# A change to a kernel

A Trainium2 kernel in Tile. Each change is traced through the code before it is run; then its result is given, and at the end why.

## The inputs

From the reference program:

~~~python
D_MODEL = 2048
BATCH = 1
SEQ = 256
DEPTH = 1
SSM_HEAD_DIM = 64
SSM_HEADS = D_MODEL // SSM_HEAD_DIM
D_SSM = SSM_HEADS * SSM_HEAD_DIM
SSM_GROUPS = 8
HEADS_PER_GROUP = SSM_HEADS // SSM_GROUPS
D_STATE = 128
CONV_WIDTH = 4
SSD_CHUNK = 128
D_XBC = D_SSM + 2 * SSM_GROUPS * D_STATE
ATT_HEAD_DIM = 128
ATT_HEADS = D_MODEL // ATT_HEAD_DIM
D_ATT = ATT_HEADS * ATT_HEAD_DIM
DILATION_PAIRS = ((128, 1), (512, 4), (2048, 16))
ATT_BLOCK = 128
D_MIX = D_SSM + D_ATT
IN_SPLITS = (D_SSM,
             D_SSM + D_XBC,
             D_SSM + D_XBC + SSM_HEADS,
             D_SSM + D_XBC + SSM_HEADS + D_ATT,
             D_SSM + D_XBC + SSM_HEADS + 2 * D_ATT)
D_IN_PROJ = D_SSM + D_XBC + SSM_HEADS + 3 * D_ATT
D_FF = 4 * D_MODEL
EPS = 1e-6
kernel_name = "hymba_ssd_dilated_swa_sqrelu"
_drawn_inputs = setup_inputs
def setup_inputs(seed: int = 0) -> dict:
    key = jax.random.key(seed)
    ks = jax.random.split(key, 16)
    L = DEPTH
    def gain(k, n):
        return 1.0 + 0.1 * jax.random.normal(k, (L, n), jnp.float32)
    dt0 = jnp.exp(jax.random.uniform(ks[5], (L, SSM_HEADS), jnp.float32,
                                     math.log(1e-3), math.log(1e-1)))
    dt_bias = dt0 + jnp.log(-jnp.expm1(-dt0))
    return {
        "x": jax.random.normal(ks[0], (BATCH, SEQ, D_MODEL), jnp.float32),
        "norm_mix_pre": gain(ks[1], D_MODEL),
        "w_in": jax.random.normal(ks[2], (L, D_MODEL, D_IN_PROJ), jnp.float32) * D_MODEL ** -0.5,
        "conv_w": jax.random.normal(ks[3], (L, CONV_WIDTH, D_XBC), jnp.float32) * CONV_WIDTH ** -0.5,
        "conv_b": 0.01 * jax.random.normal(ks[4], (L, D_XBC), jnp.float32),
        "dt_bias": dt_bias,
        "a_log": jnp.log(jax.random.uniform(ks[6], (L, SSM_HEADS), jnp.float32, 1.0, 16.0)),
        "d_skip": gain(ks[7], SSM_HEADS),
        "ssm_norm_w": gain(ks[8], D_SSM),
        "w_out": jax.random.normal(ks[9], (L, D_MIX, D_MODEL), jnp.float32) * D_MIX ** -0.5,
        "norm_mix_post": gain(ks[10], D_MODEL),
        "norm_mlp_pre": gain(ks[11], D_MODEL),
        "w_up": jax.random.normal(ks[12], (L, D_MODEL, D_FF), jnp.float32) * D_MODEL ** -0.5,
        "w_down": jax.random.normal(ks[13], (L, D_FF, D_MODEL), jnp.float32) * D_FF ** -0.5,
        "norm_mlp_post": gain(ks[14], D_MODEL),
    }
def setup_inputs(seed=0):
    import zlib
    import numpy as np
    out = dict(_drawn_inputs(seed))
    spreads = {}
    factors = {'conv_b': 5.587}
    for name, (base, spread) in spreads.items():
        noise = np.random.default_rng([zlib.crc32(name.encode()), seed]).standard_normal(out[name].shape)
        drawn = base * np.exp(spread * noise) if base else spread * noise
        out[name] = __import__('jax').numpy.asarray(drawn.astype(out[name].dtype))
    for name, factor in factors.items():
        out[name] = (out[name] * factor).astype(out[name].dtype)
    return out
~~~

## The kernel

This version passes the check below. Parts that the changes do not touch are left out, as marked.

~~~python
from collections import deque
from contextlib import ExitStack
import numpy as np
import concourse.bass as bass
import concourse.tile as tile
from concourse import mybir
from concourse._compat import with_exitstack
F32 = mybir.dt.float32
F32R = mybir.dt.float32r
BF16 = mybir.dt.bfloat16
AF = mybir.ActivationFunctionType
ALU = mybir.AluOpType
P = 128
S = 256
D = 2048
NT = S // P
NK = D // P
DSSM = 2048
NG = 8
HPG = 4
HD = 64
NST = 128
NH = 16
DH = 128
DFF = 8192
EPS = 1e-6
COL_Z = 0
COL_X = DSSM
COL_B = COL_X + DSSM
COL_C = COL_B + NG * NST
COL_DT = COL_C + NG * NST
COL_Q = COL_DT + 32
COL_K = COL_Q + NH * DH
COL_V = COL_K + NH * DH
NB = 512
KB = 2
MASKED = -1.0e30
PAIRS = ((128, 1), (512, 4), (2048, 16))
AHEAD = 1_000_000
BUFS = 5
EARLY = 5
LATE = 3
WARM = 6
STAY = 4
EIGHT = 8
FINE = 4
# ... lines 47 to 53 left out
    def ln_count(q, k):
        d = q[:, None] - k[None, :]
        n = sum(((d >= 0) & (d <= w) & (d % r == 0)).astype(np.int64) for w, r in PAIRS)
        return np.where(n > 0, np.log(np.maximum(n, 1)), MASKED)
# ... lines 58 to 61 left out
def hymba_layer(ctx: ExitStack, tc: tile.TileContext, x, norm_mix_pre, w_in, conv_w, conv_b, dt_bias, a_log,
# ... lines 63 to 65 left out
    w_in, w_out, w_up, w_down = w_in[0], w_out[0], w_up[0], w_down[0]
    xt = x[0].rearrange("(t p) d -> p t d", p=P)
    ot = out[0].rearrange("(t p) d -> p t d", p=P)
    cp = ctx.enter_context(tc.tile_pool(name="cp", bufs=1))
    edge = ctx.enter_context(tc.tile_pool(name="edge", bufs=1, side="right"))
    edge.tile([P, 120], F32, name="edge_r")
    wp = ctx.enter_context(tc.tile_pool(name="wp", bufs=1))
    pacc = ctx.enter_context(tc.tile_pool(name="pacc", bufs=6, space=bass.MemoryType.PSUM))
    psm = ctx.enter_context(tc.tile_pool(name="psm", bufs=2, space=bass.MemoryType.PSUM))
    dram = ctx.enter_context(tc.tile_pool(name="dram", bufs=1, space=bass.MemoryType.DRAM))
    qp = ctx.enter_context(tc.tile_pool(name="qp", bufs=NK // 4))
    ma = ctx.enter_context(tc.tile_pool(name="ma", bufs=4))
    us = []
    def quad(shape, dtype=F32R):
        return qp.tile(shape, dtype, name="q", tag="q")
    def oct_(pool, shape, dtype=F32R):
        return pool.tile(shape, dtype, name="m", tag="m")
    def new_u():
        us[:] = [quad([P, 4, 2, S]) for _ in range(NK // 4)]
    def u(k):
        return us[k // 4][:, k % 4]
    new_u()
    mix = [tuple(oct_(ma, [P, EIGHT, S]) for _ in range(2)) for _ in range(2)]
    def part(k):
        return *mix[k // EIGHT], k % EIGHT
    cst = cp.tile([P, consts.shape[1]], F32, name="cst")
# ... lines 92 to 96 left out
    ones = cp.tile([P, P], F32, name="ones")
    half = cp.tile([P, 16], F32, name="half")
    cp.tile([P, 80], F32, name="edge_l")
    def bank():
        return pacc.tile([P, NB], F32, name="acc")
    def psmall():
        return psm.tile([P, NB], F32, name="ps")
    def rsqrt_mean(dst, sums, n):
        m = cp.tile(list(sums.shape), F32, name="rm", bufs=2)
        nc.vector.tensor_scalar(m, sums, 1.0 / n, EPS, op0=ALU.mult, op1=ALU.add)
        nc.gpsimd.tensor_tensor(dst, m, half[:, :sums.shape[1]], op=ALU.pow)
    def split(hi, lo, src, scale=None):
        if scale is None:
            return (nc.scalar.activation(hi, src, AF.Copy),
                    nc.vector.tensor_tensor(lo, src, hi.bitcast(F32), op=ALU.subtract))
        return (nc.scalar.activation(hi, src, AF.Copy, scale=scale),
                nc.vector.scalar_tensor_tensor(lo, src, scale, hi.bitcast(F32), op0=ALU.mult, op1=ALU.subtract))
    def fetch(src, k0, c0, step=KB, into=None):
        raw = wp.tile([P, KB, NB], F32, name="raw", bufs=4) if into is None else into
        for j in range(0, KB, step):
            rs = slice((k0 + j) * P, (k0 + j + step) * P)
            nc.sync.dma_start(raw[:, j:j + step], src[rs, c0:c0 + NB].rearrange("(k p) n -> p k n", p=P))
        return raw
    def parts():
        return [wp.tile([P, KB, NB], F32R, name=n, bufs=BUFS) for n in ("hi", "lo")]
    behind = []
    def weights(src, k0, c0, fetch=fetch):
        with tc.high_priority(offset=AHEAD):
            raw = fetch(src, k0, c0)
            hi, lo = parts()
            with ExitStack() as order:
                while behind:
                    order.enter_context(tc.issue_after(behind.pop().ins))
                split(hi, lo, raw)
        return hi, lo
    waiting = deque()
    def pump(n=1):
        for _ in range(n):
            if waiting:
                work = waiting.popleft()
                if next(work, work) is not work:
                    waiting.append(work)
    def drain():
        while waiting:
            pump()
    def row_tiles(src, c0, ks, acc, acts, first=True, last=True, lag=0, at_end=None, pumps=1, fetch=fetch):
        held = {}
        n = len(ks)
        for i in range(n + lag):
# ... lines 146 to 160 left out
            pump(pumps)
    def gemm_tokens(src, c0, acts, nk, lag=0, at_end=None, pumps=1):
        acc = [bank() for _ in range(NT)]
        row_tiles(src, c0, range(nk // KB), acc, acts, True, True, lag, at_end, pumps)
        return acc
    def features():
        return [bank().rearrange("p (b s) -> p b s", b=2) for _ in range(4)]
    def products(acc, hi, lo, k0, order):
        for f, j in order:
            nc.tensor.matmul(acc[f], hi[:, j, f * P:(f + 1) * P], u(k0 + j), start=k0 + j == 0, stop=False,
                             skip_group_check=True)
        for f, j in order:
            nc.tensor.matmul(acc[f][:, 0], lo[:, j, f * P:(f + 1) * P], u(k0 + j)[:, 0], start=False,
                             stop=k0 + j == NK - 1, skip_group_check=True)
    def gemm_features(src, c0):
        acc = features()
        for k0 in range(0, NK, KB):
            hi, lo = weights(src, k0, c0)
            edges = k0 in (0, NK - KB)
            for fs in [(f,) for f in range(4)] if edges else [range(4)]:
                products(acc, hi, lo, k0, [(f, j) for f in fs for j in range(KB)])
            pump()
        return acc
    def added(dst, acc):
        with tc.high_priority(offset=AHEAD):
            for f, a in enumerate(acc):
                nc.scalar.activation(dst[:, f], a[:, 1], AF.Copy)
                nc.vector.tensor_tensor(dst[:, f], a[:, 0], dst[:, f], op=ALU.add)
    def act_u(k):
        t = us[k // 4]
        return t[:, :, 0], t[:, :, 1], k % 4
    sq1 = cp.tile([P, NT, 4], F32, name="sq1")
    rstd = cp.tile([P, NT], F32, name="rstd")
    par = cp.tile([P, P], F32, name="par")
    cw = cp.tile([P, 4, 32], F32, name="cw")
    bias_b = cp.tile([P, 32], F32, name="bias_b")
    a_b = cp.tile([P, 32], F32, name="a_b")
    skip_b = cp.tile([P, 32], F32, name="skip_b")
# ... lines 199 to 202 left out
    xp = xp_.enter_context(tc.tile_pool(name="xp", bufs=1, side="right", reuse_waits="tile"))
    xs0 = xp.tile([P, NT, D], F32, name="xs0")
    pre = xp.tile([16, P], F32, name="pre")
    rows = xp.tile([64, P], F32, name="rows")
    crow = xp.tile([P, P], F32, name="crow")
    def warm(n):
        p = psmall()
        for _ in range(n):
            nc.tensor.matmul(p[:, 0:P], ones, ones, start=True, stop=True)
    def load_x(k0):
        cs = slice(k0 * P, (k0 + KB) * P)
        nc.sync.dma_start(xs0[:, :, cs], xt[:, :, cs])
    def load_parameters():
        for r, src in enumerate((norm_mlp_pre, ssm_norm_w)):
            nc.sync.dma_start(rows[16 * r:16 * r + 16], src[0].rearrange("(k p) -> k p", p=P))
        nc.sync.dma_start(rows[32:64], conv_b[0].rearrange("(k p) -> k p", p=P))
        nc.sync.dma_start(crow, conv_w[0].rearrange("w (k p) -> (w k) p", p=P))
        nc.sync.dma_start(cst[:, P:], consts[:, P:])
        for dst, src in ((bias_b, dt_bias), (a_b, a_log), (skip_b, d_skip)):
            nc.sync.dma_start(dst, src[0].partition_broadcast(P))
    def turn_parameters():
        q = psmall()
        nc.tensor.transpose(q[:, 0:64], rows, ident[0:64, 0:64])
        nc.tensor.transpose(q[:, P:2 * P], crow, ident)
        nc.vector.tensor_copy(par[:, 16:80], q[:, 0:64])
        nc.vector.tensor_copy(cw.rearrange("p a b -> p (a b)"), q[:, P:2 * P])
    spare = [bank() for _ in range(2)]
    def turn_x(k0):
        q = [psmall() for _ in range(KB)] if k0 % (2 * KB) else spare
        for f in range(KB):
            for t in range(NT):
                ks = slice((k0 + f) * P, (k0 + f + 1) * P)
                nc.tensor.transpose(q[f][:, t * P:(t + 1) * P], xs0[:, t, ks], ident)
        return q
    def split_x(k0, q, f):
        return split(u(k0 + f)[:, 0], u(k0 + f)[:, 1], q[f][:, :S], w_pre[:, k0 + f:k0 + f + 1])
    def squares(i):
        c, t = divmod(i, NT)
        junk = xp.tile([P, NB], BF16, name="junk", bufs=2)
        nc.scalar.activation(junk, xs0[:, t, c * NB:(c + 1) * NB], AF.Square, accum_out=sq1[:, t, c:c + 1])
    def first_block():
        acc = features()
        raws = {}
        def load(k0):
            raws[k0] = fetch(w_in, k0, COL_B, step=1 if k0 < FINE else KB)
        def part(k0, hi, lo, js):
            split(hi[:, js], lo[:, js], raws[k0][:, js])
# ... lines 250 to 286 left out
    with tc.high_priority(offset=2 * AHEAD), tc.manual_schedule():
# ... lines 288 to 295 left out
    sq = cp.tile([P, NT], F32, name="sq")
    nc.vector.tensor_reduce(sq, sq1, axis=mybir.AxisListType.X, op=ALU.add)
    rsqrt_mean(rstd, sq, D)
    def over_partitions(dst, col):
        p = psmall()
        for t in range(NT):
            dg = cp.tile([P, P], F32, name="dg", bufs=2)
            nc.vector.tensor_scalar(dg, ident, col[:, t:t + 1], None, op0=ALU.mult)
            nc.tensor.matmul(p[:, t * P:(t + 1) * P], ones, dg, start=True, stop=True)
        nc.vector.tensor_copy(dst, p[:, :S])
    rbc = cp.tile([P, S], F32, name="rbc")
    over_partitions(rbc, rstd)
    rbq = cp.tile([P, S], F32, name="rbq")
    nc.vector.tensor_scalar(rbq, rbc, DH ** -0.5, None, op0=ALU.mult)
    mid = ExitStack()
    mp = mid.enter_context(tc.tile_pool(name="mp", bufs=1))
    ssd = ExitStack()
    sp1 = ssd.enter_context(tc.tile_pool(name="sp1", bufs=1, side="right", reuse_waits="tile"))
    dt = cp.tile([P, NT, 32], F32, name="dt")
    dA = cp.tile([P, NT, 32], F32, name="dA")
    acs = cp.tile([P, NT, 32], F32, name="acs")
    eacs = cp.tile([P, 32], F32, name="eacs")
    toend = cp.tile([P, 32], F32, name="toend")
    acs_d = dram.tile([32, S], F32, name="acs_d")
    def steps():
        raw = sp1.tile([P, NK, 32], F32, name="raw_dt")
        nc.scalar.dma_start(raw, w_in[:, COL_DT:COL_DT + 32].rearrange("(k p) n -> p k n", p=P))
        wdt = sp1.tile([P, NK, 64], F32R, name="wdt")
        split(wdt[:, :, 0:32], wdt[:, :, 32:64], raw)
        yield
        yield
        acc = psmall()
        for k in range(NK):
            nc.tensor.matmul(acc[:64, :S], wdt[:, k], u(k)[:, 0], start=k == 0, stop=False)
            nc.tensor.matmul(acc[:64, :S], wdt[:, k], u(k)[:, 1], start=False, stop=k == NK - 1)
        both = sp1.tile([64, S], F32, name="both")
        nc.vector.tensor_copy(both, acc[:64, :S])
        yield
        p = psmall()
        for t in range(NT):
            nc.tensor.matmul(p[:, t * 32:(t + 1) * 32], both[:, t * P:(t + 1) * P], two[:64], start=True, stop=True)
        y = sp1.tile([P, NT, 32], F32, name="dt_y")
        for t in range(NT):
            nc.vector.scalar_tensor_tensor(y[:, t], p[:, t * 32:(t + 1) * 32], rstd[:, t:t + 1], bias_b,
                                           op0=ALU.mult, op1=ALU.add)
        e = sp1.tile([P, NT, 32], F32, name="dt_e")
        nc.vector.scalar_tensor_tensor(e, y, -1.0, y, op0=ALU.mult, op1=ALU.min)
        nc.scalar.activation(e, e, AF.Exp)
        r = sp1.tile([P, NT, 32], F32, name="dt_r")
        nc.vector.tensor_scalar(r, e, 2.0, None, op0=ALU.add)
        nc.vector.reciprocal(r, r)
        s = sp1.tile([P, NT, 32], F32, name="dt_s")
        nc.vector.tensor_mul(s, e, r)
        q = sp1.tile([P, NT, 32], F32, name="dt_q")
        nc.vector.tensor_mul(q, s, s)
        h = sp1.tile([P, NT, 32], F32, name="dt_h")
# ... lines 352 to 356 left out
        ea = sp1.tile([P, 32], F32, name="dt_a")
# ... lines 358 to 364 left out
        for t in range(NT):
            nc.tensor.matmul(p[:, t * 32:(t + 1) * 32], triu, dA[:, t], start=True, stop=True)
        nc.tensor.matmul(p[:, 64:96], ones, dA[:, 0], start=True, stop=True)
        nc.vector.tensor_copy(acs.rearrange("p t h -> p (t h)"), p[:, 0:64])
        nc.scalar.activation(eacs, acs[:, 1], AF.Exp)
# ... lines 370 to 372 left out
        for t in range(NT):
            nc.tensor.matmul(p[:32, t * P:(t + 1) * P], dA[:, t], triu, start=True, stop=True)
        rowed = sp1.tile([32, S], F32, name="rowed")
        nc.vector.tensor_copy(rowed, p[:32, :S])
        nc.scalar.dma_start(acs_d, rowed)
    def conv_block(c0, ft0, acc=None):
        acc = acc or gemm_features(w_in, c0)
        dst = mp.tile([P, 4, S], F32, name="cT", bufs=5)
        for b in range(2):
            added(dst[:, 2 * b:2 * b + 2], acc[2 * b:2 * b + 2])
        for b in range(2):
            pad = sp1.tile([P, 2, S + 3], F32, name="pad", bufs=2)
            nc.gpsimd.memset(pad[:, :, 0:3], 0.0)
            nc.vector.tensor_tensor(pad[:, :, 3:], dst[:, 2 * b:2 * b + 2], rbc[:, None, :].to_broadcast([P, 2, S]),
                                    op=ALU.mult)
            for f in range(2):
                ft = ft0 + 2 * b + f
                d = dst[:, 2 * b + f]
                nc.vector.tensor_scalar(d, pad[:, f, 3:], cw[:, 3, ft:ft + 1], None, op0=ALU.mult)
                for w in (2, 1, 0):
                    nc.vector.scalar_tensor_tensor(d, pad[:, f, w:w + S], cw[:, w, ft:ft + 1], d,
                                                   op0=ALU.mult, op1=ALU.add)
                nc.scalar.activation(d, d, AF.Silu, bias=cb[:, ft:ft + 1])
        return dst
    def gate_block(c0):
        acc = gemm_tokens(w_in, c0, act_u, NK)
        dst = mp.tile([P, NT, NB], F32, name="tk", bufs=3)
        for t in range(NT):
            nc.scalar.activation(dst[:, t], acc[t], AF.Silu, scale=rstd[:, t:t + 1])
        return dst
    def ssd_group(sp, g, bT, cT, xT, z):
        hs = slice(HPG * g, HPG * (g + 1))
        bc = sp.tile([P, HPG, S], F32, name="bc")
        nc.scalar.dma_start(bc, acs_d[hs].partition_broadcast(P))
        p = psmall()
        for c in range(NT):
            cs = slice(c * P, (c + 1) * P)
            nc.tensor.matmul(p[:, cs], bT[:, cs], cT[:, cs], start=True, stop=True)
        nc.tensor.transpose(p[:, S:S + P], bT[:, 0:P], ident)
        cbm = sp.tile([P, NT, P], F32, name="cbm")
        nc.vector.tensor_tensor(cbm, p[:, :S].rearrange("p (c i) -> p c i", c=NT),
                                triu[:, None, :].to_broadcast([P, NT, P]), op=ALU.mult)
        bn = sp.tile([P, P], F32, name="bn")
        nc.vector.tensor_copy(bn, p[:, S:S + P])
# ... lines 417 to 420 left out
        xs = sp.tile([P, NT, HPG, HD], F32, name="xs")
        nc.scalar.activation(xs.rearrange("p c r d -> p c (r d)"), p, AF.Copy)
        xdt = sp.tile([P, NT, HPG, HD], F32, name="xdt")
        for c in range(NT):
            nc.vector.tensor_tensor(xdt[:, c], xs[:, c], dt[:, c, hs, None].to_broadcast([P, HPG, HD]), op=ALU.mult)
        xdd = sp.tile([P, HPG, HD], F32, name="xdd")
        nc.gpsimd.tensor_tensor(xdd, xdt[:, 0], toend[:, hs, None].to_broadcast([P, HPG, HD]), op=ALU.mult)
        for c in range(NT):
            nc.gpsimd.tensor_tensor(xs[:, c], xs[:, c], skip_b[:, hs, None].to_broadcast([P, HPG, HD]), op=ALU.mult)
        yield
        for c in range(NT):
            m = bc[:, :, c * P:(c + 1) * P]
            for r in range(HPG):
                h = HPG * g + r
                nc.vector.tensor_scalar(m[:, r], m[:, r], acs[:, c, h:h + 1], 0.0, op0=ALU.subtract, op1=ALU.min)
            nc.scalar.activation(m, m, AF.Exp)
            nc.vector.tensor_tensor(m, m, cbm[:, c, None, :].to_broadcast([P, HPG, P]), op=ALU.mult)
        p = psmall()
        nc.tensor.matmul(p[:, :S], bn, xdd.rearrange("p r d -> p (r d)"), start=True, stop=True)
        st = sp.tile([P, HPG * HD], F32, name="st")
        nc.vector.tensor_copy(st, p[:, :S])
        yield
        nc.tensor.matmul(p[:, S:], cT[:, P:], st, start=True, stop=True)
        yo = sp.tile([P, HPG, HD], F32, name="yo")
        nc.vector.tensor_tensor(yo, p[:, S:].rearrange("p (r d) -> p r d", r=HPG),
                                eacs[:, hs, None].to_broadcast([P, HPG, HD]), op=ALU.mult)
        nc.gpsimd.tensor_tensor(xs[:, 1], xs[:, 1], yo, op=ALU.add)
        p = psmall().rearrange("p (c r d) -> p c r d", c=NT, r=HPG)
        for c in range(NT):
            for r in range(HPG):
                nc.tensor.matmul(p[:, c, r], bc[:, r, c * P:(c + 1) * P], xdt[:, c, r], start=True, stop=True)
        yg = sp.tile([P, NT, HPG * HD], F32, name="yg")
        nc.vector.tensor_tensor(yg, p.rearrange("p c r d -> p c (r d)"), xs.rearrange("p c r d -> p c (r d)"),
                                op=ALU.add)
        nc.vector.tensor_tensor(yg, yg, z, op=ALU.mult)
        gs = sp.tile([P, NT], F32, name="gs")
        for c in range(NT):
            junk = sp.tile([P, HPG * HD], BF16, name="gj")
            nc.scalar.activation(junk, yg[:, c], AF.Square, accum_out=gs[:, c:c + 1])
        gr = sp.tile([P, NT], F32, name="gr")
# ... lines 461 to 474 left out
    sp = ssd.enter_context(tc.tile_pool(name="sp", bufs=2, side="right", reuse_waits="tile"))
    for hb in range(2):
        bT = conv_block(COL_B + hb * NB, 16 + 4 * hb, first if hb == 0 else None)
        if hb == 0:
            waiting.append(steps())
# ... lines 480 to 487 left out
    def attention(ap, h, qT, kT, v):
        s = psmall()
        nc.tensor.matmul(s[:, 0:P], qT[:, 0:P], kT[:, 0:P], start=True, stop=True)
        nc.tensor.matmul(s[:, P:3 * P], qT[:, P:], kT, start=True, stop=True)
        sm = ap.tile([P, 3 * P], F32, name="sm", bufs=3)
        mx = ap.tile([P, 2], F32, name="mx", bufs=3)
        den = ap.tile([P, 2], F32, name="den", bufs=3)
        spans = ((slice(0, P), m0), (slice(P, 3 * P), m1))
        for t, (cs, mk) in enumerate(spans):
            nc.vector.tensor_tensor_reduce(sm[:, cs], s[:, cs], mk, op0=ALU.add, op1=ALU.min, scale=-1.0,
                                           scalar=3.0e38, accum_out=mx[:, t:t + 1])
            nc.scalar.activation(sm[:, cs], sm[:, cs], AF.Exp, bias=mx[:, t:t + 1], scale=-1.0,
                                 accum_out=den[:, t:t + 1])
        nc.vector.reciprocal(den, den)
        for t, (cs, mk) in enumerate(spans):
            nc.vector.tensor_scalar(sm[:, cs], sm[:, cs], den[:, t:t + 1], None, op0=ALU.mult)
        yield
        p = psmall()
# ... lines 506 to 508 left out
        pT = ap.tile([P, 3 * P], F32, name="pT", bufs=3)
        nc.scalar.activation(pT, p[:, :3 * P], AF.Copy)
        yield
        o = psmall()
        nc.tensor.matmul(o[:, :S], v[:, 0], pT[:, :S], start=True, stop=False)
        nc.tensor.matmul(o[:, P:S], v[:, 1], pT[:, S:], start=False, stop=True)
        h_, l_, i = part(NH + h)
        split(h_[:, i], l_[:, i], o[:, :S])
    def queries(c0, scale):
        acc = gemm_features(w_in, c0)
        dst = mp.tile([P, 4, S], F32, name="cT", bufs=5)
        for b in range(2):
            d = dst[:, 2 * b:2 * b + 2]
            added(d, acc[2 * b:2 * b + 2])
            nc.vector.tensor_tensor(d, d, scale[:, None, :].to_broadcast([P, 2, S]), op=ALU.mult)
        return dst
    for hb in range(4):
        qT = queries(COL_Q + hb * NB, rbq)
        kT = queries(COL_K + hb * NB, rbc)
        if hb == 0:
            drain()
            ssd.close()
            mb = ctx.enter_context(tc.tile_pool(name="mb", bufs=4, side="right", reuse_waits="tile"))
            mix.extend(tuple(oct_(mb, [P, EIGHT, S]) for _ in range(2)) for _ in range(2))
            ap_ = ExitStack()
            ap = ap_.enter_context(tc.tile_pool(name="ap", bufs=2, side="right", reuse_waits="tile"))
        acc = gemm_tokens(w_in, COL_V + hb * NB, act_u, NK)
        v = mp.tile([P, NT, NB], F32, name="tk", bufs=3)
# ... lines 537 to 540 left out
    ssq = cp.tile([P, NT, 4], F32, name="ssq")
    ssh = cp.tile([P, NT, 4], F32, name="ssh")
    rm = cp.tile([P, NT], F32, name="rmix")
    rmlp = cp.tile([P, NT], F32, name="rmlp")
    rff = cp.tile([P, NT], F32, name="rff")
    def columns(n):
        return slice(n * NB, (n + 1) * NB)
    acc = [bank() for _ in range(2 * NT)]
    for k in range(EARLY):
        for b in range(2):
            row_tiles(w_out, b * NB, [k], acc[b::2], part, k == 0, False, pumps=2 if k < 2 else 1)
    assert not waiting
    ap_.close()
    mid.close()
    pp = ctx.enter_context(tc.tile_pool(name="pp", bufs=1, reuse_waits="tile"))
    turns = {"raw": 0, "hl": 0}
    def raw_tile():
        turns["raw"] += 1
        if turns["raw"] % 3:
            return wp.tile([P, KB, NB], F32, name="raw", bufs=4)
        return pp.tile([P, KB, NB], F32, name="raw_p", bufs=2)
    def hl_tiles():
        turns["hl"] += 1
        if turns["hl"] % (BUFS + 1):
            return parts()
        return [pp.tile([P, KB, NB], F32R, name=n) for n in ("hi_p", "lo_p")]
    def strip(dtype=F32):
        return pp.tile([P, NB], dtype, name="uu", tag="uu", bufs=2)
    def quarters(t):
        return t.rearrange("p (i s) -> p i s", s=P)
    class Mix:
        def __init__(self, k):
            self.k = k
        def ready(self):
            pass
        def block(self, j, t):
            h_, l_, r = part(self.k * KB + j)
            return tuple(v[:, r, t * P:(t + 1) * P] for v in (h_, l_))
        def whole(self):
            h_, l_, r = part(self.k * KB)
            return tuple(v[:, r:r + KB].bitcast(F32).rearrange("p j (t s) -> p j t s", t=NT) for v in (h_, l_))
        kept = {}
        room = []
        def two(self):
            return quad([P, 2, 2, 4, P])
        def tile(self):
            if not self.room:
                two = self.two()
                self.room.extend(two[:, i] for i in (1, 0))
            return self.room.pop()
        def source(self):
            a = strip()
            h_, l_ = self.whole()
            nc.vector.tensor_tensor(a.rearrange("p (j t s) -> p j t s", j=KB, t=NT), h_, l_, op=ALU.add)
            return quarters(a)
        def sums(self):
            if self.k not in self.kept:
                a, c = self.source(), quarters(strip())
                nc.vector.tensor_tensor(c[:, 0:2], a[:, 0::3], a[:, 1:2].to_broadcast([P, 2, P]), op=ALU.subtract)
                nc.vector.tensor_tensor(c[:, 2], a[:, 0], c[:, 1], op=ALU.add)
                nc.vector.tensor_tensor(c[:, 3], a[:, 2], c[:, 2], op=ALU.subtract)
                d = self.tile()
                split(d[:, 0], d[:, 1], c)
                self.kept[self.k] = d
            self.d = self.kept[self.k]
        def summed(self, i):
            return self.d[:, 0, i], self.d[:, 1, i]
    class Pre(Mix):
        kept = {}
        room = []
        def block(self, j, t):
            v = u(self.k * KB + j)
            return tuple(v[:, i, t * P:(t + 1) * P] for i in range(2))
        def whole(self):
            r = self.k * KB % 4
            v = us[self.k * KB // 4][:, r:r + KB].bitcast(F32)
            return tuple(v[:, :, i].rearrange("p j (t s) -> p j t s", t=NT) for i in range(2))
        def two(self):
            return oct_(ma, [P, 2, 2, 4, P])
    hid = []
    class Hidden(Mix):
        def raw(self):
            r = self.k * KB % EIGHT
            return hid[self.k * KB // EIGHT][:, r:r + KB]
        split_ = {}
        def ready(self):
            if self.k % 2 == 0 or self.k - 1 not in self.split_:
                v = quad([P, 2, 4, S])
                r = self.k // 2 * 4 % EIGHT
                split(v[:, 0], v[:, 1], hid[self.k // 2 * 4 // EIGHT][:, r:r + 4])
                self.split_[self.k // 2 * 2] = v
            self.v = self.split_[self.k // 2 * 2]
            if self.k % 2:
                del self.split_[self.k - 1]
        def block(self, j, t):
            return tuple(self.v[:, i, self.k % 2 * KB + j, t * P:(t + 1) * P] for i in range(2))
        def source(self):
            return self.raw().rearrange("p j (t s) -> p (j t) s", t=NT)
        room = []
        def sums(self):
            self.kept = {}
            super().sums()
    def aside():
        return [pp.tile([P, 3, NB], F32R, name=n) for n in ("xh", "xl")]
    class Group:
        def __init__(self, src, n, acts, by_seven):
            self.src, self.n, self.acts, self.by_seven = src, n, acts, by_seven
        def fetch(self):
            self.raw = [raw_tile() for _ in range(KB)]
            self.hl = [None, None]
            cs = slice(self.n * NB, (self.n + 2) * NB)
            for j in (1, 0) if self.by_seven else (0, 1):
                k = self.acts.k * KB + j
                nc.sync.dma_start(self.raw[j].rearrange("p b n -> p (b n)"), self.src[k * P:(k + 1) * P, cs])
        def add(self):
            if not self.by_seven:
                return
            self.x = pp.tile([P, 3, NB], F32, name="xr")
            (a0, b0), (a1, b1) = ((r[:, 0], r[:, 1]) for r in self.raw)
            e0, s, t4 = (self.x[:, i] for i in range(3))
            for dst, p, q in ((e0, a0, b0), (s, b0, b1), (b0, e0, b1), (t4, b0, a1)):
                nc.vector.tensor_tensor(dst, p, q, op=ALU.add)
        def part(self, j, tiles):
            self.hl[j] = tiles
            split(*tiles, self.raw[j])
        def divide(self):
            self.acts.ready()
            for j in (1, 0) if self.by_seven else (0, 1):
                if self.hl[j] is None:
                    self.part(j, hl_tiles())
            if self.by_seven:
                self.xhl = aside()
                split(*self.xhl, self.x)
        def plain(self, acc, first=False, last=False, ts=(0, 1), bs=(0, 1)):
            for j in range(KB):
                hi, lo = self.hl[j]
                for t in ts:
                    a_h, a_l = self.acts.block(j, t)
                    for b in bs:
                        a = acc[b + 2 * t]
                        nc.tensor.matmul(a, a_h, hi[:, b], start=first and j == 0, stop=False)
                        nc.tensor.matmul(a, a_h, lo[:, b], start=False, stop=False)
                        nc.tensor.matmul(a, a_l, hi[:, b], start=False, stop=last and j == KB - 1)
        def seven(self, acc, more, first, last):
            block, summed = self.acts.block, self.acts.summed
            (a0, e1), (a1, b1) = ([[v[:, b] for v in hl] for b in range(2)] for hl in self.hl)
            e0, s, t4 = ([v[:, i] for v in self.xhl] for i in range(3))
            for dst, (a_h, a_l), (hi, lo), own in (
                    (acc[0], block(1, 0), a1, False), (acc[1], summed(3), b1, False),
                    (more[0], block(0, 0), a0, True), (more[2], summed(2), e1, True),
                    (more[1], summed(1), e0, True), (more[3], summed(0), s, True), (acc[2], block(1, 1), t4, False)):
                nc.tensor.matmul(dst, a_h, hi, start=own and first, stop=False)
                nc.tensor.matmul(dst, a_h, lo, start=False, stop=False)
                nc.tensor.matmul(dst, a_l, hi, start=False, stop=own and last)
    groups = []
    def plan(src, n, kind, order):
        first = len(groups)
        groups.extend(Group(src, n, kind(abs(k)), by_seven) for k, by_seven in order)
        return range(first, len(groups))
    def order_of(ks, by_seven):
        return [(k, k in by_seven) for k in ks]
    at = {"fetch": 0, "add": 0, "sums": 0, "divide": 0}
    def advance(to, sums=True):
        with tc.high_priority(offset=AHEAD):
            for what, last in (("fetch", to + 2), ("divide", to), ("add", to + 1), ("sums", to + 1)):
                while at[what] <= min(last, len(groups) - 1):
                    g = groups[at[what]]
                    if what == "divide" and at["add"] == at["divide"]:
                        g.add()
                        at["add"] += 1
                    if what == "sums":
                        if g.by_seven:
                            g.acts.sums()
                    else:
                        getattr(g, what)()
                    at[what] += 1
    def run(unit, acc, more, combine=None, hooks={}, to=None, started=False):
        sevens = [i for i in unit if groups[i].by_seven]
        for i in unit[:to]:
            advance(i + 2)
            if i in sevens:
                groups[i].seven(acc, more, i == sevens[0], i == sevens[-1])
            else:
                groups[i].plain(acc, first=i == unit[0] and not started, last=i == unit[-1])
            if sevens and i == sevens[-1]:
                combine(more)
            if i - unit[0] in hooks:
                hooks[i - unit[0]]()
    def combined(r):
        def combine(more):
            u_ = strip()
            nc.scalar.activation(r[0, 0], more[0], AF.Copy)
            nc.vector.tensor_tensor(u_, r[0, 0], more[2], op=ALU.subtract)
            nc.vector.tensor_tensor(r[1, 0], more[3], u_, op=ALU.add)
            nc.vector.tensor_tensor(r[0, 1], more[1], u_, op=ALU.add)
            nc.vector.tensor_tensor(r[1, 1], more[3], r[0, 1], op=ALU.add)
        return combine
    def final(r, acc, t, b):
        nc.vector.tensor_tensor(r[t, b], acc[b + 2 * t], r[t, b], op=ALU.subtract if b else ALU.add)
    def four():
        return {(t, b): pp.tile([P, NB], F32, name="r", bufs=4) for t in range(NT) for b in range(2)}
    def squared(r, acc, t, b, n):
        nc.scalar.activation(acc[b + 2 * t], r, AF.Square, accum_out=ssq[:, t, n:n + 1])
    def weighted(r, n):
        nc.vector.tensor_mul(r, r, wpost[:, n])
    def some_of(t):
        v = cp.tile([P, 1], F32, name="some", bufs=4)
        nc.vector.tensor_scalar(v, ssq[:, t, 0:1], ssq[:, t, 1:2], D * EPS, op0=ALU.add, op1=ALU.add)
        return v
    def scale_of(dst, t, some):
        v = cp.tile([P, 1], F32, name="mean", bufs=2)
        nc.vector.tensor_scalar(v, ssq[:, t, 2:3], some, None, op0=ALU.add)
        m = cp.tile([P, 1], F32, name="mean", bufs=2)
        nc.vector.tensor_scalar(m, ssq[:, t, 3:4], v, 1.0 / D, op0=ALU.add, op1=ALU.mult)
        nc.gpsimd.tensor_tensor(dst[:, t:t + 1], m, half[:, 0:1], op=ALU.pow)
    def load_wpost(pool, src):
        w = oct_(pool, [P, 4, NB], F32)
        nc.gpsimd.dma_start(w.rearrange("p n c -> p (n c)"), src[0].partition_broadcast(P))
        return w
    wo0 = plan(w_out, 0, Mix, order_of(range(EARLY, 16), (6, 9, 12)))
    wo1 = plan(w_out, 2, Mix, order_of((0, 1, 6, 2, 4, 3, 9, 5, 12, 7, 8, 10, 11, 13, 14, 15), (6, 4, 9, 12, 8)))
    up = [plan(w_up, 2 * n, Pre,
               order_of(range(8), ()) if n == 0 else
               order_of((0, 1, 3, 2, 5, 4, 7, 6), (3, 5, 7)) if n < 7 else
               order_of((0, 1, 3, 2, 5, 4, 6, 7), (3, 5))) for n in range(8)]
    down = [plan(w_down, 2 * n, Hidden, order_of(range(32), range(4, 27, 3) if n == 0 else range(3, 25, 3)))
            for n in range(2)]
    region = tc.manual_schedule()
    region.__enter__()
    more = [psmall(), bank(), psmall(), bank()]
    r0 = four()
    def first_end():
        for t in range(NT):
            for b in range(2):
                final(r0, acc, t, b)
                squared(r0[t, b], acc, t, b, b)
        for t in range(NT):
            some[t] = some_of(t)
    some = {}
    run(wo0, acc, more, combined(r0), {len(wo0) - 1: first_end}, started=True)
    acc, more = more, acc
    r1 = {}
    h = []
    def early_loads():
        nonlocal wpost
        wpost = load_wpost(ma, norm_mix_post)
        t4 = oct_(ma, [P, 4, NB], F32)
        r1.update({(t, b): t4[:, 2 * t + b] for t in range(NT) for b in range(2)})
    def load_h(pool, src):
        for t in range(NT):
            h.append(oct_(pool, [P, D], F32))
            nc.gpsimd.dma_start(h[t], src[:, t])
    def first_weighted():
        for t in range(NT):
            for b in range(2):
                weighted(r0[t, b], b)
    wpost = None
    run(wo1, acc, more, combined(r1),
        {5: early_loads, 8: lambda: load_h(ma, xt), 9: first_weighted}, to=-LATE)
    late = wo1[-LATE:]
    hd = dram.tile([P, NT, D], F32, name="hd")
    new_u()
    def sum_up(t, n):
        r = (r0, r1)[n // 2][t, n % 2]
        nc.vector.scalar_tensor_tensor(h[t][:, columns(n)], r, rm[:, t:t + 1], h[t][:, columns(n)],
                                       op0=ALU.mult, op1=ALU.add)
    def turn(t, n):
        for f in range(4):
            k = 4 * n + f
            nc.tensor.transpose(more[n][:, f * P:(f + 1) * P], h[t][:, k * P:(k + 1) * P], ident)
    def split_turned(t, n):
        v = quarters(strip())
        for f in range(4):
            k = 4 * n + f
            nc.scalar.activation(v[:, f], more[n][:, f * P:(f + 1) * P], AF.Copy, scale=w_mlp[:, k:k + 1])
        hi, lo = (us[n][:, :, i, t * P:(t + 1) * P] for i in range(2))
        nc.vector.tensor_copy(hi, v)
        nc.vector.tensor_tensor(lo, v, hi.bitcast(F32), op=ALU.subtract)
    def square_sums(t):
        for n in range(4):
            nc.scalar.activation(strip(BF16), h[t][:, columns(n)], AF.Square, accum_out=ssh[:, t, n:n + 1])
        v = cp.tile([P, 1], F32, name="some", bufs=4)
        nc.vector.tensor_reduce(v, ssh[:, t], axis=mybir.AxisListType.X, op=ALU.add)
        m = cp.tile([P, 1], F32, name="mean", bufs=2)
        nc.vector.tensor_scalar(m, v, D * EPS, 1.0 / D, op0=ALU.add, op1=ALU.mult)
        nc.gpsimd.tensor_tensor(rmlp[:, t:t + 1], m, half[:, 0:1], op=ALU.pow)
        nc.gpsimd.dma_start(hd[:, t], h[t])
    def last_of(t, b):
        final(r1, acc, t, b)
        squared(r1[t, b], acc, t, b, 2 + b)
# ... lines 831 to 834 left out
    with tc.high_priority(offset=AHEAD):
        g0.part(0, [v[:, 0:KB] for v in aside()])
    def ahead(g, j):
        with tc.high_priority(offset=AHEAD):
            g.part(j, hl_tiles())
    for b in range(2):
        for g in (x_, y_, z_):
            g.plain(acc, last=g is z_, ts=(0,), bs=(b,))
        last_of(0, b)
        if b == 0:
# ... lines 845 to 848 left out
    x_.plain(acc, ts=(1,))
    advance(lead[0])
    weighted(r1[0, 1], 3)
    y_.plain(acc, ts=(1,))
# ... lines 853 to 856 left out
    split_turned(0, 0)
    z_.plain(acc, last=True, ts=(1,))
    advance(lead[1])
    split_turned(0, 1)
    g0.plain(acc, first=True, ts=(0,))
    for b in range(2):
        last_of(1, b)
# ... lines 864 to 868 left out
    g1.plain(acc, ts=(0,))
# ... lines 870 to 875 left out
    split_turned(0, 2)
    g0.plain(acc, first=True, ts=(1,))
    split_turned(1, 1)
    advance(lead[2])
    sum_up(1, 2)
    g1.plain(acc, ts=(1,))
# ... lines 882 to 885 left out
    g2.plain(acc, ts=(0,))
# ... lines 887 to 891 left out
    g2.plain(acc, ts=(1,))
    split_turned(1, 3)
    ending = deque()
    def up_end(r, acc, n):
        def end():
            for t in range(NT):
                for b in range(2):
                    if n:
                        final(r, acc, t, b)
                    nc.scalar.activation(r[t, b], r[t, b] if n else acc[b + 2 * t], AF.Relu, scale=rmlp[:, t:t + 1])
                    nc.scalar.activation(r[t, b], r[t, b], AF.Square)
            ending.append((r, acc, n))
        return end
    def turned():
        r, acc, n = ending.popleft()
        hid.append(oct_(mb if n < 4 else ma, [P, EIGHT, S], F32))
        for t in range(NT):
            for b in range(2):
                bk = acc[b + 2 * t]
                for f in range(4):
                    nc.tensor.transpose(bk[:, f * P:(f + 1) * P], r[t, b][:, f * P:(f + 1) * P], ident)
                nc.scalar.activation(hid[n][:, 4 * b:4 * b + 4, t * P:(t + 1) * P],
                                     bk.rearrange("p (f s) -> p f s", f=4), AF.Copy)
    for n in range(8):
        r = four()
        unit = up[n] if n else up[0][LATE:]
        hooks = {len(unit) - 1: up_end(r, acc, n)}
        if n:
            hooks[1] = turned
        else:
            hooks.update({0: Pre(3).sums, 1: lambda: (square_sums(0), Pre(5).sums()),
                          2: lambda: (square_sums(1), Pre(7).sums())})
        run(unit, acc, more, combined(r), hooks, started=n == 0)
        acc, more = more, acc
    r0 = four()
    run(down[0], acc, more, combined(r0), {1: turned, 31: first_end})
    acc, more = more, acc
    h.clear()
    r1.clear()
    def late_loads():
        nonlocal wpost
        wpost = load_wpost(mb, norm_mlp_post)
        t4 = oct_(mb, [P, 4, NB], F32)
        r1.update({(t, b): t4[:, 2 * t + b] for t in range(NT) for b in range(2)})
    run(down[1], acc, more, combined(r1),
        {8: late_loads, 18: lambda: load_h(mb, hd), 20: first_weighted}, to=-LATE)
    late = down[1][-LATE:]
    advance(late[-1])
    def finish(t):
        def end(b):
            final(r1, acc, t, b)
            squared(r1[t, b], acc, t, b, 2 + b)
            weighted(r1[t, b], 2 + b)
        return end
    def results(t):
        scale_of(rff, t, some[t])
        for n, cs in enumerate((slice(0, 256), slice(256, 512), *(slice(c, c + NB) for c in (512, 1024, 1536)))):
            q = max(n - 1, 0)
            r = (r0, r1)[q // 2][t, q % 2]
            nc.vector.scalar_tensor_tensor(h[t][:, cs], r[:, cs.start - q * NB:cs.stop - q * NB], rff[:, t:t + 1],
                                           h[t][:, cs], op0=ALU.mult, op1=ALU.add)
            (nc.sync, nc.scalar)[n % 2].dma_start(ot[:, t, cs], h[t][:, cs])
    for t in range(NT):
        for b in range(2):
            for i in late:
                groups[i].plain(acc, last=i == late[-1], ts=(t,), bs=(b,))
            finish(t)(b)
        results(t)
    region.__exit__(None, None, None)
_INS = ['x', 'norm_mix_pre', 'w_in', 'conv_w', 'conv_b', 'dt_bias', 'a_log', 'd_skip', 'ssm_norm_w', 'w_out',
        'norm_mix_post', 'norm_mlp_pre', 'w_up', 'w_down', 'norm_mlp_post']
def kernel(**inputs):
    import concourse.bacc as _bacc
    from concourse.bass_utils import run_bass_kernel_spmd as _run
    nc = _bacc.Bacc("TRN2", target_bir_lowering=False, num_devices=1)
    given = {name: np.ascontiguousarray(inputs[name]) for name in _INS}
    given["consts"] = constants()
    arrays, args = {}, []
    for name, a in given.items():
        arrays[f"in_{name}_dram"] = a
        args.append(nc.dram_tensor(f"in_{name}_dram", a.shape, mybir.dt.from_np(a.dtype), kind="ExternalInput").ap())
    args.append(nc.dram_tensor("out_0_dram", (1, S, D), F32, kind="ExternalOutput").ap())
# ... lines 974 to 978 left out
~~~

## The check

Each version is built for the chip and then run in the instruction-level simulator with its race detector on. The run must end, and the outputs must be finite and agree with the reference within bounds. A version can fail by a data race, a semaphore race, a deadlock, NaN or inf, wrong values, a read of memory that it has not written, or a refusal by the build. The simulator fills memory that was never written with NaN and refuses most reads of bytes that still belong to an earlier tile. Tile gives a tile its slot at its first write; tiles of one tag take their slots in the order in which the code first writes them, while other ready work may be reordered; a deadlock over slots is found when the kernel is built.

## Change 1, to the kernel above

~~~diff
--- before.py
+++ after.py
@@ -596,7 +596,7 @@
         def sums(self):
             if self.k not in self.kept:
                 a, c = self.source(), quarters(strip())
-                nc.vector.tensor_tensor(c[:, 0:2], a[:, 0::3], a[:, 1:2].to_broadcast([P, 2, P]), op=ALU.subtract)
+                nc.vector.tensor_tensor(c[:, 0:2], a[:, 1::2], a[:, 0:2], op=ALU.subtract)
                 nc.vector.tensor_tensor(c[:, 2], a[:, 0], c[:, 1], op=ALU.add)
                 nc.vector.tensor_tensor(c[:, 3], a[:, 2], c[:, 2], op=ALU.subtract)
                 d = self.tile()
@@ -652,14 +652,16 @@
             for j in (1, 0) if self.by_seven else (0, 1):
                 k = self.acts.k * KB + j
                 nc.sync.dma_start(self.raw[j].rearrange("p b n -> p (b n)"), self.src[k * P:(k + 1) * P, cs])
+            if self.by_seven:
+                nc.gpsimd.dma_start(self.raw[0][:, 1], self.src[k * P + P:(k + 2) * P, (self.n + 1) * NB:cs.stop],
+                                    accum_op=ALU.add)
         def add(self):
             if not self.by_seven:
                 return
             self.x = pp.tile([P, 3, NB], F32, name="xr")
-            (a0, b0), (a1, b1) = ((r[:, 0], r[:, 1]) for r in self.raw)
-            e0, s, t4 = (self.x[:, i] for i in range(3))
-            for dst, p, q in ((e0, a0, b0), (s, b0, b1), (b0, e0, b1), (t4, b0, a1)):
-                nc.vector.tensor_tensor(dst, p, q, op=ALU.add)
+            nc.vector.tensor_tensor(self.x[:, 0], self.raw[0][:, 1], self.raw[0][:, 0], op=ALU.subtract)
+            nc.vector.tensor_tensor(self.x[:, 1:3], self.raw[1], self.x[:, 0:1].to_broadcast([P, KB, NB]),
+                                    op=ALU.subtract)
         def part(self, j, tiles):
             self.hl[j] = tiles
             split(*tiles, self.raw[j])
@@ -668,6 +670,8 @@
             for j in (1, 0) if self.by_seven else (0, 1):
                 if self.hl[j] is None:
                     self.part(j, hl_tiles())
+                if j and self.by_seven:
+                    self.add()
             if self.by_seven:
                 self.xhl = aside()
                 split(*self.xhl, self.x)
@@ -683,12 +687,12 @@
                         nc.tensor.matmul(a, a_l, hi[:, b], start=False, stop=last and j == KB - 1)
         def seven(self, acc, more, first, last):
             block, summed = self.acts.block, self.acts.summed
-            (a0, e1), (a1, b1) = ([[v[:, b] for v in hl] for b in range(2)] for hl in self.hl)
-            e0, s, t4 = ([v[:, i] for v in self.xhl] for i in range(3))
+            (a0, s), (a1, b1) = ([[v[:, b] for v in hl] for b in range(2)] for hl in self.hl)
+            x0, x1, x2 = ([v[:, i] for v in self.xhl] for i in range(3))
             for dst, (a_h, a_l), (hi, lo), own in (
                     (acc[0], block(1, 0), a1, False), (acc[1], summed(3), b1, False),
-                    (more[0], block(0, 0), a0, True), (more[2], summed(2), e1, True),
-                    (more[1], summed(1), e0, True), (more[3], summed(0), s, True), (acc[2], block(1, 1), t4, False)):
+                    (more[0], block(0, 0), a0, True), (more[3], summed(0), s, True),
+                    (more[2], summed(2), x0, True), (more[1], summed(1), x2, True), (acc[2], block(1, 1), x1, False)):
                 nc.tensor.matmul(dst, a_h, hi, start=own and first, stop=False)
                 nc.tensor.matmul(dst, a_h, lo, start=False, stop=False)
                 nc.tensor.matmul(dst, a_l, hi, start=False, stop=own and last)
@@ -699,15 +703,12 @@
         return range(first, len(groups))
     def order_of(ks, by_seven):
         return [(k, k in by_seven) for k in ks]
-    at = {"fetch": 0, "add": 0, "sums": 0, "divide": 0}
+    at = {"fetch": 0, "sums": 0, "divide": 0}
     def advance(to, sums=True):
         with tc.high_priority(offset=AHEAD):
-            for what, last in (("fetch", to + 2), ("divide", to), ("add", to + 1), ("sums", to + 1)):
+            for what, last in (("fetch", to + 2), ("divide", to), ("sums", to + 1)):
                 while at[what] <= min(last, len(groups) - 1):
                     g = groups[at[what]]
-                    if what == "divide" and at["add"] == at["divide"]:
-                        g.add()
-                        at["add"] += 1
                     if what == "sums":
                         if g.by_seven:
                             g.acts.sums()
@@ -730,13 +731,13 @@
         def combine(more):
             u_ = strip()
             nc.scalar.activation(r[0, 0], more[0], AF.Copy)
-            nc.vector.tensor_tensor(u_, r[0, 0], more[2], op=ALU.subtract)
+            nc.vector.tensor_tensor(u_, more[2], r[0, 0], op=ALU.add)
             nc.vector.tensor_tensor(r[1, 0], more[3], u_, op=ALU.add)
             nc.vector.tensor_tensor(r[0, 1], more[1], u_, op=ALU.add)
             nc.vector.tensor_tensor(r[1, 1], more[3], r[0, 1], op=ALU.add)
         return combine
     def final(r, acc, t, b):
-        nc.vector.tensor_tensor(r[t, b], acc[b + 2 * t], r[t, b], op=ALU.subtract if b else ALU.add)
+        nc.vector.tensor_tensor(r[t, b], acc[b + 2 * t], r[t, b], op=ALU.add)
     def four():
         return {(t, b): pp.tile([P, NB], F32, name="r", bufs=4) for t in range(NT) for b in range(2)}
     def squared(r, acc, t, b, n):
@@ -757,13 +758,14 @@
         w = oct_(pool, [P, 4, NB], F32)
         nc.gpsimd.dma_start(w.rearrange("p n c -> p (n c)"), src[0].partition_broadcast(P))
         return w
-    wo0 = plan(w_out, 0, Mix, order_of(range(EARLY, 16), (6, 9, 12)))
+    wo0 = plan(w_out, 0, Mix, order_of((5, 6, 7, 9, 10, 8, 11, 12, 13, 14, 15), (6, 9, 8, 12)))
     wo1 = plan(w_out, 2, Mix, order_of((0, 1, 6, 2, 4, 3, 9, 5, 12, 7, 8, 10, 11, 13, 14, 15), (6, 4, 9, 12, 8)))
     up = [plan(w_up, 2 * n, Pre,
                order_of(range(8), ()) if n == 0 else
-               order_of((0, 1, 3, 2, 5, 4, 7, 6), (3, 5, 7)) if n < 7 else
-               order_of((0, 1, 3, 2, 5, 4, 6, 7), (3, 5))) for n in range(8)]
-    down = [plan(w_down, 2 * n, Hidden, order_of(range(32), range(4, 27, 3) if n == 0 else range(3, 25, 3)))
+               order_of((0, 2, 3, 4, 1, 5, 7, 6), (3, 1, 7)) if n < 7 else
+               order_of((0, 2, 3, 4, 1, 5, 6, 7), (3, 1))) for n in range(8)]
+    down = [plan(w_down, 2 * n, Hidden, order_of(range(32), (4, 7, 9, 12, 15, 17, 20, 23, 25, 28) if n == 0 else
+                     (3, 6, 8, 11, 14, 16, 19, 22, 24, 27)))
             for n in range(2)]
     region = tc.manual_schedule()
     region.__enter__()
@@ -919,7 +921,7 @@
         if n:
             hooks[1] = turned
         else:
-            hooks.update({0: Pre(3).sums, 1: lambda: (square_sums(0), Pre(5).sums()),
+            hooks.update({0: Pre(3).sums, 1: lambda: (square_sums(0), Pre(1).sums()),
                           2: lambda: (square_sums(1), Pre(7).sums())})
         run(unit, acc, more, combined(r), hooks, started=n == 0)
         acc, more = more, acc
~~~

### Trace

1. Hunks in order.
 - `Mix.sums`: `c[:, 0:2]` from `a[:, 1::2]` and `a[:, 0:2]`; tag `uu`.
 - `fetch`: a Pool DMA with `accum_op=ALU.add` into `raw[0][:, 1]`; tags `raw`, `raw_p`.
 - `add`: two subtracts into `xr`.
 - `divide`: `add` called after part 1.
 - `seven`: operands renamed, order within `more` changed.
 - `advance`: the "add" stage is gone.
 - `combined`, `final`: signs.
 - `plan`: orders of `wo0`, `up`, `down`; the hook `Pre(5)` becomes `Pre(1)`.

2. Algebra. Quarters of `a` are in (j t) order: x0=(j0,t0), x1=(j0,t1), x2=(j1,t0), x3=(j1,t1). New c0=x1-x0, c1=x3-x1, c2=x0+x3-x1, c3=x2-c2. Both slices are [P,2,P]; `Hidden.source` also gives [P,4,128].
 With s=b0+b1 in `raw[0][:, 1]`, `x[:, 0]`=s-a0 and `x[:, 1:3]`=(a1,b1)-(s-a0), that is X1=a0+a1-s and X2=a0-b0.
 The products are acc0+=x2·a1, acc1+=c3·b1, m0=x0·a0, m3=c0·s, m2=c2·(s-a0), m1=c1·X2, acc2+=x3·X1.

3. Combining. u=m2+m0=x0·s+(x3-x1)(s-a0).
 - (0,0): x2a1+x0a0, right.
 - (0,1): u+m1=x0s+(x3-x1)b1; adding c3·b1 leaves x0b0+x2b1, right.
 - (1,1): m3+u+m1=x1s+(x3-x1)b1=x1b0+x3b1, right.
 - (1,0): m3+u=x1a0+x3(s-a0); adding x3(a0+a1-s) gives x1a0+x3a1, right.
 `final` now adds everywhere, matching all four. Each combining instruction has one PSUM input and one SBUF input, so the limit of one PSUM tensor input holds.

4. Is the accumulate source the right block? The loop for a seven runs j=1 then j=0, so `k = acts.k*KB` remains. Rows `k*P+P:(k+2)*P` are 128 rows of j=1; columns `(n+1)*NB:(n+2)*NB` are 512 wide. That is b1, added onto b0. Source and destination are both F32. The Trainium skill's DMA page ties accumulate during DMA to the GpSimd queue, and this one is on `nc.gpsimd`.

5. Is it ordered? The same page says that an accumulate reads its destination and writes it later, and needs the earlier DMA's full semaphore. The sync DMA writes the whole of `raw[0]`, the accumulate writes half of that tile, and both go through tile accesses, so a tracked write-after-write dependency makes Pool wait. `add` and `part(0, ...)` read `raw[0]` after it in code, a tracked read-after-write. `part(1)` reads only `raw[1]`, which the accumulate does not touch (its source is DRAM). No race is left.

6. `x[:, 1:3]` reads `x[:, 0:1]` broadcast to [P,2,512] and `raw[1]` as [P,2,512]; output and input do not overlap. `raw[1]` is no longer overwritten, and the old overwrite of `b0` is gone. `hl[0]` is (a0,s), as `seven` unpacks it.

7. Does removing the early add starve `raw`? Six slots (four `raw`, two `raw_p`) hold three groups. `advance(to)` fetches to+2, and where the calls go up by one, group to-1 was divided in the previous call, so its readers, now including `add`, are all earlier. On the first call, fetches 0..4 precede divides 0..2: fetch 3 waits for divide 0, which is plain (k=5), and the accumulate of group 3 waits behind it on Pool. Divide 1 needs the accumulate of group 1, earlier on Pool. No cycle.

8. Can another Pool instruction close a cycle? Candidates include the loads from the hooks of `wo1`. `load_h` at hook 8 needs an `ma` slot of `mix[1]`, whose last reader is k=7 at index 9, emitted after that hook. An accumulate queued behind it and needed by index 9 would hang. The last seven of `wo1` is k=8 at index 10, fetched at run index 6 by `advance(8)`, before hook 8. The next accumulate is for `up[1]` index 2, emitted at `up[0]` index 6, long after. `load_wpost` at hook 5 waits for matmuls up to index 5 only, already emitted. In `down[1]`, hooks 8 and 18 take slots of `hid[0..3]`, whose readers (divides and sums up to k=15) come by run index 13. Closed.

9. `xh`/`xl` have one buffer. Divide of `to` comes before run to-2, so a seven at distance 1 would be the risk. `wo0` sevens sit at indices 1,3,5,7; `up` at 2,4,6; `down` at gaps of 2 and 3. With gap 2, the split waits for seven to-2, whose inputs were all produced earlier. The `hi`/`lo` pairs (five plus one) serve three groups as before.

10. Quads: four slots. `Mix.kept` gets (6,9), (8,12), then 4: three tiles, all read before the end of `run(wo1)`, and then the `us` tiles follow. In `down`, a sums tile serves two sevens: (4,7),(9,12),(15,17),(20,23),(25,28). At run 6, sums for 9 are allocated while (4,7) is live and split pairs (6,7),(8,9) are live: four. At 12, pairs (12,13),(14,15) plus two sums tiles: four. At 17, pairs (16,17),(18,19) plus two: four. At 22, the same. `down[1]` has pairs (3,6),(8,11),(14,16),(19,22),(24,27), again at most two of each kind. Ten sevens is even, so `room` is empty at the switch.

11. `up` orders. `Pre` tiles hold (3,1) and (7). `Pre(1).sums` reads `us[0]`, already written by `split_turned`, and runs before the sums stage of `up[1]`. Tile (7) is last read in `up[6]` and frees a slot for `hid[6]`; (3,1) is last read in `up[7]`, before `turned` in `down[0]` stores `hid[7]`. `us[0]` is now read until index 4 of `up[7]`; the first `Hidden` split quad is made at index 6, the second at `down[0]` index 0, so slots exist.

12. Starts and stops. Every unit begins and ends with a plain group: `wo0` 5/15, `up` 0/6 (last unit 0/7), `down` 0/31. The late three of `down[1]` are 29..31, all plain. `more` uses four separate banks with start at the first seven and stop at the last, so reordering inside `seven` clears nothing. More sevens add a little rounding, still with hi/lo splits.

13. Weighing: left-out lines 831 to 891 handle `x_`, `y_`, `z_` and `g0`; how they choose their groups is unseen, though `late` and the first of `up[0]` hold only plain groups. The riskiest new access is the accumulate into `raw[0][:, 1]`. Its order is closed by the tracked accesses to `raw[0]`, and its place on Pool by the hooks' indices. No fault follows from the steps; the forecast is a pass, with residual doubt on Pool-queue blocking and rounding.

Verdict before the run: it passes the check (chance of passing: 86 in 100).

### Result

The version passed the check.

## Why change 1 passed

A near version deadlocked:

~~~text
DeadlockException: Deadlock detected!
Tile xh_7687 (needed by I-7689, InstActivation from kernel.py::110) is waiting for a slot of tag 'xh' (without tag= or offset=, a tile's tag is its name) of pool 'pp' (bufs=1); all of that tag's slots are held by xh_7644.
Tile raw_7777 (needed by I-7779, InstDMACopy from kernel.py::654) is waiting for a slot of tag 'raw' (without tag= or offset=, a tile's tag is its name) of pool 'wp' (bufs=4); all of that tag's slots are held by raw_7628, raw_7629, raw_7673, raw_7736.
If the tiles on a line above must be live at the same time, raise bufs= for their tag or give some of them another tag.
  line 975, in kernel: with tile.TileContext(nc) as tc:
~~~

From that version to this one:

~~~diff
--- before.py
+++ after.py
@@ -763,7 +763,8 @@
     up = [plan(w_up, 2 * n, Pre,
                order_of(range(8), ()) if n == 0 else
-               order_of((0, 2, 3, 1, 5, 4, 7, 6), (3, 1, 5, 7)) if n < 7 else
-               order_of((0, 1, 3, 2, 5, 4, 6, 7), (3, 5))) for n in range(8)]
-    down = [plan(w_down, 2 * n, Hidden, order_of(range(32), range(4, 29, 3) if n == 0 else range(3, 28, 3)))
+               order_of((0, 2, 3, 4, 1, 5, 7, 6), (3, 1, 7)) if n < 7 else
+               order_of((0, 2, 3, 4, 1, 5, 6, 7), (3, 1))) for n in range(8)]
+    down = [plan(w_down, 2 * n, Hidden, order_of(range(32), (4, 7, 9, 12, 15, 17, 20, 23, 25, 28) if n == 0 else
+                     (3, 6, 8, 11, 14, 16, 19, 22, 24, 27)))
             for n in range(2)]
     region = tc.manual_schedule()
@@ -922,5 +923,5 @@
         else:
             hooks.update({0: Pre(3).sums, 1: lambda: (square_sums(0), Pre(1).sums()),
-                          2: lambda: (square_sums(1), Pre(5).sums()), 3: Pre(7).sums})
+                          2: lambda: (square_sums(1), Pre(7).sums())})
         run(unit, acc, more, combined(r), hooks, started=n == 0)
         acc, more = more, acc
~~~

The easiest place to break is the single `xh`/`xl` buffer: `aside()` takes `pp` tiles at `bufs=1`. `run` calls `advance(i + 2)` before group i's products, so a divide runs two indices ahead.

From `up[1]` on, `hooks[1] = turned` comes after index 1. Its ScalarE copies empty the old `acc` banks, which are now `more`; the first `seven`, at index 2, overwrites them.

The near order `(0, 2, 3, 1, 5, 4, 7, 6)` with `(3, 1, 5, 7)` puts sevens at indices 2, 3, 4 and 6. Index 3's split into `xh` is then issued before that hook. It waits for index 2's `xh`, held until that `seven` ends; that `seven` waits for `turned`'s copies, which stand behind the split on ScalarE: a cycle.

The message names `xh_7687` waiting for `xh_7644`. Only one fetched group's raw tile lies between them (`raw_7673`), so the two divides are consecutive. The `raw` wait follows from it. The unit (`up[1]`) and the bank link are likely; the message names neither.

The new order `(0, 2, 3, 4, 1, 5, 7, 6)` with `(3, 1, 7)` puts sevens at 2, 4 and 6. Index 4's split is issued at index 2, after the hook. The rule is the code's order plus the message's slot rule.

On a chip. No chip run of this version is shown, and a pass in the simulator leaves that open.

The trace in hindsight. The forecast was right. Step 9 decided it: one `xh`/`xl` buffer, and "a seven at distance 1 would be the risk". It did not trace why distance 1 fails: it omits that the first `seven` needs `more` emptied by `turned`, whose ScalarE copies must precede the split.

Step 9's "`up` at 2,4,6" is false for `up[7]`, which has sevens at 2 and 4, and for `up[0]`, which has none. Step 12's "up 0/6 (last unit 0/7)" is false for `up[0]`, which is `range(8)` and also ends at 7. Step 6's "`raw[1]` is no longer overwritten" is false: the old `add` wrote only into `self.x` and `b0`, and `b0` is `raw[0][:, 1]`, so `raw[1]` was never overwritten.

The pass settles, for the simulator, the doubts about the Pool queue and rounding. The groups `x_`, `y_`, `z_` and `g0` rested on left-out lines.

To carry over. When a change reorders groups that share a one-buffer tile and are divided ahead, check the distance between its users, and whether the engine that fills it must also empty the PSUM banks the earlier user needs.
